# Row sums of a 32 by 512 by 1024 float32 array

A Trainium2 kernel in Tile, and a series of changes to it. Each change is traced through the code, then its result is given.

The 16384 rows are spread over 128 partitions, 128 rows each, and row j of a partition is summed into column j of `sums`. Blocks of 16 rows pass through the three tensors of `bufs`, loaded on `nc.sync`; the load named "first" brings seven of the last sixteen rows ahead, and the other nine come as `six`, `two`, `left` and `right`. `nc.vector` reduces the first seven loads with `vec`, raising `summed`, which gates the loads that reuse a buffer; the remaining rows are shared between `halves` on `nc.vector` and `act` on `nc.scalar`. The last row arrives in two parts, and the sum of `part` is written into the first element of `whole` so that one more `halves` finishes it. Columns 0 to 111 are stored early from `nc.scalar`, and columns 112 to 127 from `nc.sync` after `paired` and `acts` reach their full counts.

## The reference

~~~python
import numpy as np
def setup_inputs():
    batch, seq, dim = 32, 512, 1024
    return {
        "x": np.random.randn(batch, seq, dim).astype(np.float32),
    }
def reference(x: np.ndarray) -> np.ndarray:
    return np.sum(x, axis=-1).astype(np.float32)
import numpy as _np_drawn
_drawn = setup_inputs
def setup_inputs():
    _np_drawn.random.seed(184264718)
    return _drawn()
~~~

## The kernel

This version passes the check below.

~~~python
from contextlib import ExitStack
import concourse.bass as bass
import concourse.tile as tile
from concourse import mybir
from concourse._compat import with_exitstack
def issue_first_load_at_entry(nc):
    main, *rest = nc.main_func.blocks
    SP = mybir.EngineType.SP
    for block in rest:
        insts = list(block.instructions)
        at = next(
            (k for k, i in enumerate(insts) if isinstance(i, mybir.InstDMACopy) and i.engine == SP),
            None,
        )
        if at is None:
            continue
        load = insts.pop(at)
        assert not load.sync_info.on_wait
        block.instructions = insts
        entry = list(main.instructions)
        k = next(k for k, i in enumerate(entry) if isinstance(i, mybir.InstDrain) and i.engine == SP)
        main.instructions = entry[:k] + [load] + entry[k:]
        return
@with_exitstack
def kernel_body(
    ctx: ExitStack,
    tc: tile.TileContext,
    x: bass.AP,
    out: bass.AP,
):
    nc = tc.nc
    nc.at_finalize(issue_first_load_at_entry)
    tc.close()
    tc.compile()
    fp32 = mybir.dt.float32
    P = 128
    batch, seq, dim = x.shape
    rows = batch * seq
    J = rows // P
    BIG = 16
    x_r = x.flatten_outer_dims()
    out_r = out.rearrange("b s -> (b s)")
    ONE = BIG
    TWO = J - ONE
    def region(first, n):
        lo, hi = first * P, (first + n) * P
        return (
            x_r[lo:hi, :].rearrange("(p j) d -> p j d", j=n),
            out_r[lo:hi].rearrange("(p j) -> p j", j=n),
        )
    x_a, out_a = region(0, ONE)
    x_b, out_b = region(ONE, TWO)
    def rows_from(j, n):
        if j < ONE:
            return x_a[:, j : j + n, :]
        return x_b[:, j - ONE : j - ONE + n, :]
    last = J // BIG - 1
    tail = last * BIG
    FIRST = 7
    c, width = 536, 488
    bufs = [
        ctx.enter_context(nc.sbuf_tensor(f"rows_{k}", [P, BIG * dim + 4], fp32))
        for k in range(3)
    ]
    sums = ctx.enter_context(nc.sbuf_tensor("sums", [P, J], fp32))
    unread = [
        ctx.enter_context(nc.psum_tensor(f"unread_{k}", [P, dim], fp32)) for k in range(4)
    ]
    def semaphore(name):
        return ctx.enter_context(nc.semaphore(name=name))
    def block_of(t, a, n):
        return t[:, a * dim : (a + n) * dim].rearrange("p (n d) -> p n d", d=dim)
    def load(dst, src, k):
        sem = semaphore(f"load_{k}")
        nc.sync.dma_start(out=dst, in_=src).then_inc(sem, 16)
        return sem
    summed = semaphore("summed")
    def vec(j, block):
        n = block.shape[1]
        return nc.vector.tensor_reduce(
            out=sums[:, j : j + n],
            in_=block,
            axis=mybir.AxisListType.X,
            op=mybir.AluOpType.add,
        )
    def halves(dst, src):
        n = src.shape[-1] // 2
        return nc.vector.tensor_tensor_reduce(
            out=src[:, :n],
            in0=src[:, :n],
            in1=src[:, n:],
            scale=1.0,
            scalar=0.0,
            op0=mybir.AluOpType.add,
            op1=mybir.AluOpType.add,
            accum_out=dst,
        )
    acts = semaphore("acts")
    n_acts = 0
    def act(j, src, landed=None):
        nonlocal n_acts
        if landed is not None:
            nc.scalar.wait_ge(landed, 16)
        if n_acts >= len(unread):
            nc.scalar.wait_ge(acts, n_acts - len(unread) + 1)
        nc.scalar.activation(
            out=unread[n_acts % len(unread)][:, :],
            in_=src,
            func=mybir.ActivationFunctionType.Copy,
            accum_out=sums[:, j : j + 1],
        ).then_inc(acts, 1)
        n_acts += 1
    t = bufs[0]
    block = block_of(t, 0, FIRST)
    landed = load(block, rows_from(tail, FIRST), "first")
    loads = [(landed, tail, block)]
    for g in range(last):
        t = bufs[(1 + g) % 3]
        if g > 0:
            nc.sync.wait_ge(summed, max(1, g - 1))
        block = block_of(t, 0, BIG)
        loads.append((load(block, rows_from(g * BIG, BIG), g), g * BIG, block))
    a = BIG - 1
    t = bufs[(1 + last) % 3]
    whole = t[:, a * dim + c : BIG * dim + 2]
    part = t[:, a * dim : a * dim + c]
    nc.vector.memset(whole[:, width + 1 :], 0.0)
    for landed, j, block in loads[:-1]:
        nc.vector.wait_ge(landed, 16)
        vec(j, block).then_inc(summed, 1)
    nc.sync.wait_ge(summed, last - 1)
    six = load(block_of(t, FIRST, 6), rows_from(tail + FIRST, 6), "six")
    two = load(block_of(t, FIRST + 6, 2), rows_from(tail + FIRST + 6, 2), "two")
    j = tail + a
    row = rows_from(j, 1)[:, 0, :]
    left = load(part, row[:, :c], "left")
    right = load(whole[:, 1 : width + 1], row[:, c:], "right")
    paired = semaphore("paired")
    pieces = (loads[-1] + (7,), (six, tail + FIRST, block_of(t, FIRST, 6), 2),
              (two, tail + FIRST + 6, block_of(t, FIRST + 6, 2), 1))
    for k, (landed, first, block, n_act) in enumerate(pieces):
        n = block.shape[1]
        nc.vector.wait_ge(landed, 16)
        for q in range(n - n_act):
            op = halves(sums[:, first + q : first + q + 1], block[:, q, :])
            if q == n - n_act - 1:
                op.then_inc(paired, 1)
        for q in range(n - n_act, n):
            act(first + q, block[:, q, :], landed if q == n - n_act else None)
    early = semaphore("early")
    nc.scalar.wait_ge(acts, 7)
    nc.scalar.wait_ge(paired, 1)
    nc.scalar.wait_ge(two, 16)
    nc.scalar.dma_start(out=out_b[:, : TWO - BIG], in_=sums[:, ONE : J - BIG]).then_inc(early, 16)
    nc.scalar.dma_start(out=out_a, in_=sums[:, :ONE]).then_inc(early, 16)
    nc.scalar.wait_ge(early, 32)
    carried = semaphore("carried")
    nc.vector.wait_ge(left, 16)
    halves(whole[:, :1], part).then_inc(carried, 1)
    nc.vector.wait_ge(right, 16)
    nc.vector.wait_ge(carried, 1)
    halves(sums[:, j : j + 1], whole).then_inc(paired, 1)
    stored = semaphore("stored")
    nc.sync.wait_ge(paired, len(pieces) + 1)
    nc.sync.wait_ge(acts, n_acts)
    nc.sync.dma_start(out=out_b[:, TWO - BIG :], in_=sums[:, J - BIG :]).then_inc(stored, 16)
    nc.sync.wait_ge(stored, 16)
_INS = ['x']
_OUTS = [((32, 512), 'float32')]
def kernel(**inputs):
    import numpy as _np
    import concourse.bacc as _bacc
    import concourse.tile as _tile
    from concourse import mybir as _mybir
    from concourse.bass_utils import run_bass_kernel_spmd as _run
    nc = _bacc.Bacc("TRN2", target_bir_lowering=False, num_devices=1)
    arrays, args = {}, []
    for name in _INS:
        a = _np.ascontiguousarray(inputs[name])
        if a.dtype.kind in "iu":
            a = a.astype(_np.int64)
        arrays[f"in_{name}_dram"] = a
        args.append(nc.dram_tensor(f"in_{name}_dram", a.shape, _mybir.dt.from_np(a.dtype), kind="ExternalInput").ap())
    for i, (shape, dtype) in enumerate(_OUTS):
        dt = _mybir.dt.from_np(_np.dtype(dtype))
        args.append(nc.dram_tensor(f"out_{i}_dram", shape, dt, kind="ExternalOutput").ap())
    with _tile.TileContext(nc) as tc:
        kernel_body(tc, *args)
    r = _run(nc, [arrays], core_ids=[0])
    got = tuple(r.results[0][f"out_{i}_dram"] for i in range(len(_OUTS)))
    return got[0]
~~~

## The check

Each version is built for the chip and then run in the instruction-level simulator with its race detector on. The run must end, and the outputs must be finite and agree with the reference within bounds. A version can fail by a data race (a PSUM bank conflict among them), a semaphore race, a deadlock, NaN or inf, wrong values, a read of memory that it has not written, or a refusal by the build. The simulator fills memory that was never written with NaN and refuses most reads of bytes that still belong to an earlier tile. Tile gives a tile its slot at its first write; tiles of one tag take their slots in the order in which the code first writes them, while other ready work may be reordered; a deadlock over slots is found when the kernel is built.

## Change 1, to the kernel above

~~~diff
--- before.py
+++ after.py
@@ -72,7 +72,10 @@
         return t[:, a * dim : (a + n) * dim].rearrange("p (n d) -> p n d", d=dim)
     def load(dst, src, k):
         sem = semaphore(f"load_{k}")
-        nc.sync.dma_start(out=dst, in_=src).then_inc(sem, 16)
+        if k == "first":
+            nc.sync.dma_start(out=dst, in_=src).then_inc(sem, 16)
+        else:
+            nc.gpsimd.dma_start(out=dst, in_=src, single_packet=True).then_inc(sem, 16)
         return sem
     summed = semaphore("summed")
     def vec(j, block):
@@ -116,8 +119,8 @@
     loads = [(landed, tail, block)]
     for g in range(last):
         t = bufs[(1 + g) % 3]
-        if g > 0:
-            nc.sync.wait_ge(summed, max(1, g - 1))
+        if g > 1:
+            nc.gpsimd.wait_ge(summed, g - 1)
         block = block_of(t, 0, BIG)
         loads.append((load(block, rows_from(g * BIG, BIG), g), g * BIG, block))
     a = BIG - 1
@@ -128,7 +131,7 @@
     for landed, j, block in loads[:-1]:
         nc.vector.wait_ge(landed, 16)
         vec(j, block).then_inc(summed, 1)
-    nc.sync.wait_ge(summed, last - 1)
+    nc.gpsimd.wait_ge(summed, last - 1)
     six = load(block_of(t, FIRST, 6), rows_from(tail + FIRST, 6), "six")
     two = load(block_of(t, FIRST + 6, 2), rows_from(tail + FIRST + 6, 2), "two")
     j = tail + a
~~~

The change moves every load but the one named "first" from nc.sync to nc.gpsimd with single_packet=True, and moves the waits on summed there, dropping the one before g = 1. Two things are to be checked: whether each load into a reused buffer of bufs is still held until vec has read that buffer, and whether the first DMA on nc.sync is still the wait-free load that issue_first_load_at_entry moves.

The index `(1 + g) % 3` sends loads g = 0 to 6 to `bufs[1]`, `bufs[2]`, `bufs[0]`, `bufs[1]`, `bufs[2]`, `bufs[0]`, `bufs[1]`, and "first" uses `bufs[0]`. `vec` takes them in list order after `nc.vector.wait_ge(landed, 16)`, so `summed` is 1 when "first" is read and g + 2 when load g is read. On the queue that now issues the loads, g = 2 waits for 1 ("first"), g = 3 for 2 (load 0), g = 4 for 3, g = 5 for 4, g = 6 for 5 (load 3). Load 1 is the first user of `bufs[2]`, and the memset element 16385 lies past its 16384. `nc.gpsimd.wait_ge(summed, last - 1)` asks for 6, the read of load 4, ahead of `six`, `two`, `left` and `right`. Each overwrite follows its read.

`load` keeps `nc.sync.dma_start` for `k == "first"`, and that call precedes the waits on `paired` and `acts` on `nc.sync`. The search therefore finds it first, `on_wait` is empty, and the assertion is satisfied.

Verdict: it passes the check.

Result: the version passed the check.

## Change 2, to the kernel above

~~~diff
--- before.py
+++ after.py
@@ -110,58 +110,61 @@
             accum_out=sums[:, j : j + 1],
         ).then_inc(acts, 1)
         n_acts += 1
-    t = bufs[0]
-    block = block_of(t, 0, FIRST)
-    landed = load(block, rows_from(tail, FIRST), "first")
-    loads = [(landed, tail, block)]
+    loads = []
     for g in range(last):
-        t = bufs[(1 + g) % 3]
-        if g > 0:
-            nc.sync.wait_ge(summed, max(1, g - 1))
+        t = bufs[g % 3]
+        if g == 2:
+            nc.sync.wait_ge(loads[0][0], 16)
+        elif g > 2:
+            nc.sync.wait_ge(summed, g - 2)
         block = block_of(t, 0, BIG)
         loads.append((load(block, rows_from(g * BIG, BIG), g), g * BIG, block))
+    t = bufs[last % 3]
     a = BIG - 1
-    t = bufs[(1 + last) % 3]
+    j = tail + a
     whole = t[:, a * dim + c : BIG * dim + 2]
     part = t[:, a * dim : a * dim + c]
     nc.vector.memset(whole[:, width + 1 :], 0.0)
-    for landed, j, block in loads[:-1]:
+    nc.sync.wait_ge(summed, last - 2)
+    ten = load(block_of(t, 0, 10), rows_from(tail, 10), "ten")
+    four = load(block_of(t, 10, 4), rows_from(tail + 10, 4), "four")
+    line = rows_from(tail + 14, 2).rearrange("p n d -> p (n d)")
+    left = load(t[:, 14 * dim : a * dim + c], line[:, : dim + c], "left")
+    right = load(whole[:, 1 : width + 1], line[:, dim + c :], "right")
+    for landed, first, block in loads[:-1]:
         nc.vector.wait_ge(landed, 16)
-        vec(j, block).then_inc(summed, 1)
-    nc.sync.wait_ge(summed, last - 1)
-    six = load(block_of(t, FIRST, 6), rows_from(tail + FIRST, 6), "six")
-    two = load(block_of(t, FIRST + 6, 2), rows_from(tail + FIRST + 6, 2), "two")
-    j = tail + a
-    row = rows_from(j, 1)[:, 0, :]
-    left = load(part, row[:, :c], "left")
-    right = load(whole[:, 1 : width + 1], row[:, c:], "right")
+        vec(first, block).then_inc(summed, 1)
     paired = semaphore("paired")
-    pieces = (loads[-1] + (7,), (six, tail + FIRST, block_of(t, FIRST, 6), 2),
-              (two, tail + FIRST + 6, block_of(t, FIRST + 6, 2), 1))
-    for k, (landed, first, block, n_act) in enumerate(pieces):
+    landed, first, block = loads[-1]
+    nc.vector.wait_ge(landed, 16)
+    vec(first, block[:, :10, :]).then_inc(paired, 1)
+    for q in range(10, BIG):
+        act(first + q, block[:, q, :], landed if q == 10 else None)
+    pieces = ((ten, tail, block_of(t, 0, 10), 4), (four, tail + 10, block_of(t, 10, 4), 1))
+    for landed, first, block, n_act in pieces:
         n = block.shape[1]
         nc.vector.wait_ge(landed, 16)
         for q in range(n - n_act):
-            op = halves(sums[:, first + q : first + q + 1], block[:, q, :])
-            if q == n - n_act - 1:
-                op.then_inc(paired, 1)
+            halves(sums[:, first + q : first + q + 1], block[:, q, :])
         for q in range(n - n_act, n):
             act(first + q, block[:, q, :], landed if q == n - n_act else None)
+    act(j - 1, block_of(t, 14, 1)[:, 0, :], left)
     early = semaphore("early")
-    nc.scalar.wait_ge(acts, 7)
+    nc.scalar.wait_ge(acts, 6)
     nc.scalar.wait_ge(paired, 1)
-    nc.scalar.wait_ge(two, 16)
+    nc.scalar.wait_ge(left, 16)
     nc.scalar.dma_start(out=out_b[:, : TWO - BIG], in_=sums[:, ONE : J - BIG]).then_inc(early, 16)
     nc.scalar.dma_start(out=out_a, in_=sums[:, :ONE]).then_inc(early, 16)
     nc.scalar.wait_ge(early, 32)
     carried = semaphore("carried")
+    done = semaphore("done")
     nc.vector.wait_ge(left, 16)
     halves(whole[:, :1], part).then_inc(carried, 1)
     nc.vector.wait_ge(right, 16)
     nc.vector.wait_ge(carried, 1)
-    halves(sums[:, j : j + 1], whole).then_inc(paired, 1)
+    halves(sums[:, j : j + 1], whole).then_inc(done, 1)
     stored = semaphore("stored")
-    nc.sync.wait_ge(paired, len(pieces) + 1)
+    nc.sync.wait_ge(done, 1)
     nc.sync.wait_ge(acts, n_acts)
     nc.sync.dma_start(out=out_b[:, TWO - BIG :], in_=sums[:, J - BIG :]).then_inc(stored, 16)
     nc.sync.wait_ge(stored, 16)
~~~

The change drops the "first" load, rotates bufs from g % 3, loads the last sixteen rows as ten, four, left and right, and ends on a new semaphore done. Two things are to be checked: whether the waits on summed hold each load until vec has read the buffer it overwrites, and whether done and acts together cover every write to sums that the last store reads.

The rotation `bufs[g % 3]` sends loads 0 to 6 to buffers 0, 1, 2, 0, 1, 2, 0. `vec` over `loads[:-1]` raises `summed` to g + 1 after load g is read. `nc.sync.wait_ge(summed, g - 2)` makes load 3 wait for 1 (load 0 read), load 4 for 2, load 5 for 3 and load 6 for 4 (load 3 read); loads 0 to 2 meet fresh buffers. The tail goes to `bufs[1]`, last used by load 4, and `nc.sync.wait_ge(summed, last - 2)` asks for 5, the read of load 4. No load overtakes a read.

Columns 112 to 127 are the last store's source. `halves` writes 112 to 117, 122 to 124 and 127; `act` writes 118 to 121, 125 and 126. The acts number 6 + 4 + 1 + 1 = 12, which is the `n_acts` waited for. `done` is raised by the call that writes column 127, last on `nc.vector`. The Trainium skill's page "PSUM — Partial Sum Buffer" states that this queue is strict FIFO and that attached increments fire on completion, so `done` covers the other nine vector writes.

Verdict: it passes the check.

Result: the version passed the check.

## Change 3, on top of change 2

~~~diff
--- before.py
+++ after.py
@@ -56,8 +56,7 @@
         return x_b[:, j - ONE : j - ONE + n, :]
     last = J // BIG - 1
     tail = last * BIG
-    FIRST = 7
-    c, width = 536, 488
+    c, width = 464, 560
     bufs = [
         ctx.enter_context(nc.sbuf_tensor(f"rows_{k}", [P, BIG * dim + 4], fp32))
         for k in range(3)
~~~

The change removes FIRST and sets the split of the last row to c = 464 and width = 560. Two things are to be checked: whether part, whole, the memset element and the left and right loads still tile the row with even lengths for halves, and whether no remaining line of the body uses FIRST.

With `c, width = 464, 560` the two parts add up to 1024. `whole` runs from 15 * 1024 + 464 = 15824 to 16386, which is 562 elements, and `part` from 15360 to 15824, which is 464. `halves` splits them into 281 + 281 and 232 + 232, with nothing left over.

`left` fills 14336 to 15823, 1488 elements, from `line[:, : dim + c]`, also 1488. `right` fills `whole[:, 1 : width + 1]`, elements 15825 to 16384, from the remaining 560 of `line`. `whole[:, width + 1 :]` is the single element 16385, inside the 16388 of the buffer and past the 16384 that the block loads write, so its zero survives. Element 15824 receives the sum of `part` before `whole` is read, ordered by `carried`. Every element of `whole` is written, and the row is covered once.

In the version it starts from, the tail is placed with literals: `block_of(t, 0, 10)`, `block_of(t, 10, 4)`, `rows_from(tail + 14, 2)`. The assignment was the only line holding `FIRST`, so its removal leaves no undefined name.

Verdict: it passes the check.

Result: the version passed the check.

## Change 4, on top of change 1

~~~diff
--- before.py
+++ after.py
@@ -56,13 +56,16 @@
         return x_b[:, j - ONE : j - ONE + n, :]
     last = J // BIG - 1
     tail = last * BIG
-    FIRST = 7
-    c, width = 536, 488
+    FIRST = 8
     bufs = [
-        ctx.enter_context(nc.sbuf_tensor(f"rows_{k}", [P, BIG * dim + 4], fp32))
+        ctx.enter_context(nc.sbuf_tensor(f"rows_{k}", [P, BIG * dim], fp32))
         for k in range(3)
     ]
     sums = ctx.enter_context(nc.sbuf_tensor("sums", [P, J], fp32))
+    SIXTH, EIGHTH = 484, 774
+    ends = ctx.enter_context(
+        nc.sbuf_tensor("ends", [P, 2 * dim - SIXTH - EIGHTH + 4], fp32)
+    )
     unread = [
         ctx.enter_context(nc.psum_tensor(f"unread_{k}", [P, dim], fp32)) for k in range(4)
     ]
@@ -123,48 +126,64 @@
             nc.gpsimd.wait_ge(summed, g - 1)
         block = block_of(t, 0, BIG)
         loads.append((load(block, rows_from(g * BIG, BIG), g), g * BIG, block))
-    a = BIG - 1
+    j = tail + FIRST
     t = bufs[(1 + last) % 3]
-    whole = t[:, a * dim + c : BIG * dim + 2]
-    part = t[:, a * dim : a * dim + c]
-    nc.vector.memset(whole[:, width + 1 :], 0.0)
-    for landed, j, block in loads[:-1]:
+    rows5, left6 = block_of(t, 0, 5), t[:, 5 * dim : 5 * dim + SIXTH]
+    c = 6 * dim
+    row7, left8 = t[:, c : c + dim], t[:, c + dim : c + dim + EIGHTH]
+    six = dim - SIXTH + 2
+    whole6, whole8 = ends[:, :six], ends[:, six:]
+    right6, right8 = whole6[:, 1:-1], whole8[:, 1:-1]
+    nc.vector.memset(ends[:, six - 1 :: whole8.shape[-1]], 0.0)
+    for landed, first, block in loads[:-1]:
         nc.vector.wait_ge(landed, 16)
-        vec(j, block).then_inc(summed, 1)
+        vec(first, block).then_inc(summed, 1)
     nc.gpsimd.wait_ge(summed, last - 1)
-    six = load(block_of(t, FIRST, 6), rows_from(tail + FIRST, 6), "six")
-    two = load(block_of(t, FIRST + 6, 2), rows_from(tail + FIRST + 6, 2), "two")
-    j = tail + a
-    row = rows_from(j, 1)[:, 0, :]
-    left = load(part, row[:, :c], "left")
-    right = load(whole[:, 1 : width + 1], row[:, c:], "right")
+    line = rows_from(j, 8).rearrange("p n d -> p (n d)")
+    runs = ((t[:, : 5 * dim + SIXTH], 0), (t[:, c : c + dim + EIGHTH], 6 * dim),
+            (right6, 5 * dim + SIXTH), (right8, 7 * dim + EIGHTH))
+    five, seventh, sixth, eighth = (
+        load(dst, line[:, at : at + dst.shape[-1]], f"run_{k}")
+        for k, (dst, at) in enumerate(runs)
+    )
+    def sum_of(row):
+        return sums[:, j + row : j + row + 1]
     paired = semaphore("paired")
-    pieces = (loads[-1] + (7,), (six, tail + FIRST, block_of(t, FIRST, 6), 2),
-              (two, tail + FIRST + 6, block_of(t, FIRST + 6, 2), 1))
-    for k, (landed, first, block, n_act) in enumerate(pieces):
-        n = block.shape[1]
-        nc.vector.wait_ge(landed, 16)
-        for q in range(n - n_act):
-            op = halves(sums[:, first + q : first + q + 1], block[:, q, :])
-            if q == n - n_act - 1:
-                op.then_inc(paired, 1)
-        for q in range(n - n_act, n):
-            act(first + q, block[:, q, :], landed if q == n - n_act else None)
+    carried = semaphore("carried")
+    landed, first, block = loads[-1]
+    n_pairs = 10
+    nc.vector.wait_ge(landed, 16)
+    for q in range(n_pairs):
+        op = halves(sums[:, first + q : first + q + 1], block[:, q, :])
+    op.then_inc(paired, 1)
+    for q in range(n_pairs, BIG):
+        act(first + q, block[:, q, :], landed if q == n_pairs else None)
+    n_early = n_acts
+    nc.vector.wait_ge(five, 16)
+    halves(whole6[:, :1], left6).then_inc(carried, 1)
+    for q in range(3):
+        halves(sum_of(q), rows5[:, q, :])
+    for q in range(3, 5):
+        act(j + q, rows5[:, q, :], five if q == 3 else None)
+    act(j + 6, row7, seventh)
     early = semaphore("early")
-    nc.scalar.wait_ge(acts, 7)
+    nc.scalar.wait_ge(acts, n_early)
     nc.scalar.wait_ge(paired, 1)
-    nc.scalar.wait_ge(two, 16)
+    nc.scalar.wait_ge(seventh, 16)
     nc.scalar.dma_start(out=out_b[:, : TWO - BIG], in_=sums[:, ONE : J - BIG]).then_inc(early, 16)
     nc.scalar.dma_start(out=out_a, in_=sums[:, :ONE]).then_inc(early, 16)
     nc.scalar.wait_ge(early, 32)
-    carried = semaphore("carried")
-    nc.vector.wait_ge(left, 16)
-    halves(whole[:, :1], part).then_inc(carried, 1)
-    nc.vector.wait_ge(right, 16)
+    done = semaphore("done")
+    nc.vector.wait_ge(seventh, 16)
+    halves(whole8[:, :1], left8).then_inc(carried, 1)
+    nc.vector.wait_ge(sixth, 16)
     nc.vector.wait_ge(carried, 1)
-    halves(sums[:, j : j + 1], whole).then_inc(paired, 1)
+    halves(sum_of(5), whole6)
+    nc.vector.wait_ge(eighth, 16)
+    nc.vector.wait_ge(carried, 2)
+    halves(sum_of(7), whole8).then_inc(done, 1)
     stored = semaphore("stored")
-    nc.sync.wait_ge(paired, len(pieces) + 1)
+    nc.sync.wait_ge(done, 1)
     nc.sync.wait_ge(acts, n_acts)
     nc.sync.dma_start(out=out_b[:, TWO - BIG :], in_=sums[:, J - BIG :]).then_inc(stored, 16)
     nc.sync.wait_ge(stored, 16)
~~~

The change loads eight rows first, splits the last eight into four runs, and puts the right parts of two rows in a new tensor ends. Two things are to be checked: whether the strided memset on ends zeroes exactly the last element of whole6 and of whole8, and whether the waits on carried, sixth and eighth order each halves call after the data it reads.

The split gives `six` = 1024 - 484 + 2 = 542, so `whole6` is elements 0 to 541 of `ends` and `whole8` is 542 to 793, 252 elements. The slice `ends[:, six - 1 :: whole8.shape[-1]]` starts at 541 with step 252: it names 541 and 793, and the next, 1045, is past 794. Those are the two last elements. `right6` (1 to 540) and `right8` (543 to 792) leave both alone, so the zeros stay.

On `nc.vector`, the wait for `five` precedes `halves(whole6[:, :1], left6)`, which raises `carried` to 1; the wait for `seventh` precedes `halves(whole8[:, :1], left8)`, which raises it to 2. `sum_of(5)` is issued after `sixth` is 16 and `carried` at least 1; `sum_of(7)` after `eighth` is 16 and `carried` at least 2. Each reads a landed right part, its carried element and its zero.

The `sums` columns also close: 112 to 119 by `vec` on "first", 120 to 122, 125 and 127 by `halves`, 123, 124 and 126 by `act`.

Verdict: it passes the check.

Result: the version passed the check.

## Change 5, on top of change 3

~~~diff
--- before.py
+++ after.py
@@ -144,7 +144,9 @@
         n = block.shape[1]
         nc.vector.wait_ge(landed, 16)
         for q in range(n - n_act):
-            halves(sums[:, first + q : first + q + 1], block[:, q, :])
+            op = halves(sums[:, first + q : first + q + 1], block[:, q, :])
+            if q == n - n_act - 1:
+                op.then_inc(paired, 1)
         for q in range(n - n_act, n):
             act(first + q, block[:, q, :], landed if q == n - n_act else None)
     act(j - 1, block_of(t, 14, 1)[:, 0, :], left)
@@ -156,14 +158,13 @@
     nc.scalar.dma_start(out=out_a, in_=sums[:, :ONE]).then_inc(early, 16)
     nc.scalar.wait_ge(early, 32)
     carried = semaphore("carried")
-    done = semaphore("done")
     nc.vector.wait_ge(left, 16)
     halves(whole[:, :1], part).then_inc(carried, 1)
     nc.vector.wait_ge(right, 16)
     nc.vector.wait_ge(carried, 1)
-    halves(sums[:, j : j + 1], whole).then_inc(done, 1)
+    halves(sums[:, j : j + 1], whole).then_inc(paired, 1)
     stored = semaphore("stored")
-    nc.sync.wait_ge(done, 1)
+    nc.sync.wait_ge(paired, len(pieces) + 1)
     nc.sync.wait_ge(acts, n_acts)
     nc.sync.dma_start(out=out_b[:, TWO - BIG :], in_=sums[:, J - BIG :]).then_inc(stored, 16)
     nc.sync.wait_ge(stored, 16)
~~~

The change makes the last halves of each piece increment paired, drops done, and has the final store wait for paired to reach len(pieces) + 1. Two things are to be checked: whether the early store's wait for paired at 1 still covers the sums it reads, and whether the count len(pieces) + 1 is reached only after the halves call on whole has written sums.

On `nc.vector` the first increment of `paired` is `vec(first, block[:, :10, :]).then_inc(paired, 1)`, behind the six `vec` calls for columns 0 to 95. At `paired` = 1 columns 0 to 105 are written, and `nc.scalar.wait_ge(acts, 6)` adds 106 to 111. The early store is covered.

The later increments come from the last `halves` of `ten`, the last `halves` of `four`, and `halves(sums[:, j : j + 1], whole)`. With the `vec` that makes four in all. `pieces` has two entries, so `len(pieces) + 1` is 3, and the third increment belongs to `four`, the write of column 124. After it `nc.vector` still has to wait for `left`, run `halves(whole[:, :1], part)`, wait for `right` and `carried`, and only then write column 127.

`nc.sync.wait_ge(acts, n_acts)` asks for 12 activations; the last of these needs `left`, and none depends on `right` or on that vector write. The final store reads `sums[:, J - BIG :]`, columns 112 to 127, so its read of column 127 is unordered with the write: a data race.

Verdict: it fails with a data race.

Result: the version failed with a data race.

~~~text
RaceCondition: Single-core race (core 0)
READ(sums) without proper synchronization with prior op WRITE(sums) which is DVE instruction #29, but this READ is only synchronized with DVE instructions through #26. The current op is SDMA packets on HWDGE queue of SP (qSPDynamicHW) engines 0,1,2,3,4,5,6,7,8,9,10,11,12,13,14,15 (#11 on engine 0).
Prior Instruction I-160 : DVE TENSOR_TENSOR_REDUCE_ADD_ADD wait:S[carried]>=1 out=[dt.float32@rows_1_set+15824:[[16388, 128], [1, 281]], dt.float32@sums_set+127:[[128, 128], [1, 1]]] in=[dt.float32@rows_1_set+15824:[[16388, 128], [1, 281]], dt.float32@rows_1_set+16105:[[16388, 128], [1, 281]], 0, 1] isa_opcode=174 verify=True op_name=TENSOR_TENSOR_REDUCE_ADD_ADD rd1_en=True subdim=0 shape=CustomDveShape.TTSS imm2=0.0 row=1 perf_max=0 stateful=False 
[cut]
~~~

## Change 6, on top of change 4

~~~diff
--- before.py
+++ after.py
@@ -58,7 +58,7 @@
     tail = last * BIG
     FIRST = 8
     bufs = [
-        ctx.enter_context(nc.sbuf_tensor(f"rows_{k}", [P, BIG * dim], fp32))
+        ctx.enter_context(nc.sbuf_tensor(f"rows_{k}", [P, BIG * dim + 4], fp32))
         for k in range(3)
     ]
     sums = ctx.enter_context(nc.sbuf_tensor("sums", [P, J], fp32))
@@ -177,10 +177,9 @@
     nc.vector.wait_ge(seventh, 16)
     halves(whole8[:, :1], left8).then_inc(carried, 1)
     nc.vector.wait_ge(sixth, 16)
-    nc.vector.wait_ge(carried, 1)
+    nc.vector.wait_ge(carried, 2)
     halves(sum_of(5), whole6)
     nc.vector.wait_ge(eighth, 16)
-    nc.vector.wait_ge(carried, 2)
     halves(sum_of(7), whole8).then_inc(done, 1)
     stored = semaphore("stored")
     nc.sync.wait_ge(done, 1)
~~~

The change widens each tensor of bufs by four elements and replaces the separate waits for carried at 1 and 2 with one wait at 2 before sum_of(5). Two things are to be checked: whether bufs, sums and ends together still fit in a partition, and whether both increments of carried come from halves calls issued before the single wait.

Each tensor of `bufs` becomes 16 * 1024 + 4 = 16388 floats, 65552 bytes in a partition, and three take 196656. `sums` adds 512 bytes and `ends`, with 794 floats, adds 3176, for 200344 in all. The Trainium skill's page "SBUF — State Buffer" gives about 208 KiB usable per partition, 212992 bytes, so the allocation fits. Loads and views still address columns below 16384 of each buffer, and the four extra elements are neither read nor written.

`halves(whole6[:, :1], left6).then_inc(carried, 1)` stands after the wait for `five`, and `halves(whole8[:, :1], left8).then_inc(carried, 1)` after the wait for `seventh`. Both precede `nc.vector.wait_ge(carried, 2)` on the same queue, so the count of 2 is reached without anything behind the wait. Once it passes, the first elements of `whole6` and `whole8` are both written. `sixth` is awaited before `sum_of(5)`, and `nc.vector.wait_ge(eighth, 16)` still stands before `sum_of(7)`, so both right parts have landed when they are read.

Verdict: it passes the check.

Result: the version passed the check.

## Change 7, on top of change 4

~~~diff
--- before.py
+++ after.py
@@ -58,14 +58,10 @@
     tail = last * BIG
     FIRST = 8
     bufs = [
-        ctx.enter_context(nc.sbuf_tensor(f"rows_{k}", [P, BIG * dim], fp32))
+        ctx.enter_context(nc.sbuf_tensor(f"rows_{k}", [P, BIG * dim + 4], fp32))
         for k in range(3)
     ]
     sums = ctx.enter_context(nc.sbuf_tensor("sums", [P, J], fp32))
-    SIXTH, EIGHTH = 484, 774
-    ends = ctx.enter_context(
-        nc.sbuf_tensor("ends", [P, 2 * dim - SIXTH - EIGHTH + 4], fp32)
-    )
     unread = [
         ctx.enter_context(nc.psum_tensor(f"unread_{k}", [P, dim], fp32)) for k in range(4)
     ]
@@ -127,14 +123,17 @@
         block = block_of(t, 0, BIG)
         loads.append((load(block, rows_from(g * BIG, BIG), g), g * BIG, block))
     j = tail + FIRST
+    SIXTH, EIGHTH = 484, 774
     t = bufs[(1 + last) % 3]
+    def right_part(at, n):
+        return t[:, at : at + n + 2], t[:, at + 1 : at + n + 1]
     rows5, left6 = block_of(t, 0, 5), t[:, 5 * dim : 5 * dim + SIXTH]
-    c = 6 * dim
+    c = 7 * dim
     row7, left8 = t[:, c : c + dim], t[:, c + dim : c + dim + EIGHTH]
-    six = dim - SIXTH + 2
-    whole6, whole8 = ends[:, :six], ends[:, six:]
-    right6, right8 = whole6[:, 1:-1], whole8[:, 1:-1]
-    nc.vector.memset(ends[:, six - 1 :: whole8.shape[-1]], 0.0)
+    whole6, right6 = right_part(6 * dim, dim - SIXTH)
+    whole8, right8 = right_part(9 * dim, dim - EIGHTH)
+    zeros = [at * dim + dim - n + 1 for at, n in ((6, SIXTH), (9, EIGHTH))]
+    nc.vector.memset(t[:, zeros[0] : zeros[1] + 1 : zeros[1] - zeros[0]], 0.0)
     for landed, first, block in loads[:-1]:
         nc.vector.wait_ge(landed, 16)
         vec(first, block).then_inc(summed, 1)
@@ -177,10 +176,9 @@
     nc.vector.wait_ge(seventh, 16)
     halves(whole8[:, :1], left8).then_inc(carried, 1)
     nc.vector.wait_ge(sixth, 16)
-    nc.vector.wait_ge(carried, 1)
+    nc.vector.wait_ge(carried, 2)
     halves(sum_of(5), whole6)
     nc.vector.wait_ge(eighth, 16)
-    nc.vector.wait_ge(carried, 2)
     halves(sum_of(7), whole8).then_inc(done, 1)
     stored = semaphore("stored")
     nc.sync.wait_ge(done, 1)
~~~

The change removes ends, places whole6 and whole8 inside t with their zeros set by a strided memset on t, and waits once for carried at 2. Two things are to be checked: whether the regions of the four runs, whole6 and whole8 within t are disjoint, and whether the memset zeros are ordered against the loads into bufs[2] and still there when halves reads them.

Within `t` the runs cover 0 to 5603 and 7168 to 8965, `whole6` covers 6144 to 6685 and `whole8` covers 9216 to 9467. These ranges do not meet, and `zeros` is 6685 and 9467, the last element of each `whole`. The layout of the tail is disjoint.

`t` is `bufs[2]`, and the memset is the first instruction on `nc.vector`. Load g = 1 also writes `bufs[2]`, elements 0 to 16383, which now includes both zeros. `if g > 1:` leaves that load without a wait on `nc.gpsimd`, and the memset raises no semaphore. The two writes of `bufs[2]` have no order between them: a late memset would put zeros into rows that `vec` sums, an early one is overwritten. This is a data race.

A second fault lies behind it. Load g = 4 fills the same range after the memset, and `right6` and `right8` stop short of 6685 and 9467, so `halves` would add stray row data there. The race is met first because load 1 is issued at the start, while `halves` reads those elements at the end.

Verdict: it fails with a data race.

Result: the version failed with a data race.

~~~text
RaceCondition: Single-core race (core 0)
WRITE(rows_2) without proper synchronization with prior op WRITE(rows_2) which is DVE instruction #1, but this WRITE is only synchronized with DVE instructions through #0. The current op is SDMA packets on SWDGE queue 0 (qPoolDynamic) engines 0,1,2,3,4,5,6,7,8,9,10,11,12,13,14,15 (#1 on engine 0).
Prior Instruction I-96 : DVE Memset out=[dt.float32@rows_2_set+6685:[[16388, 128], [2782, 2]]] mode=Const constant=0 
Current Instruction I-85 :  PL DMACopy out=[dt.float32@rows_2_set:[[16388, 128], [1, 16384]]] in=[dt.float32@in_x_dram_set+2097152:[[114688, 128], [1, 16384]]] queue=qPoolDynamic mode=Copy oob_is_err=True cce_op=AluOpType.bypass single_packet=True ant_dge_precooked=False  update:S[load_1]+=16
~~~

## Change 8, on top of change 3

~~~diff
--- before.py
+++ after.py
@@ -144,7 +144,9 @@
         n = block.shape[1]
         nc.vector.wait_ge(landed, 16)
         for q in range(n - n_act):
-            halves(sums[:, first + q : first + q + 1], block[:, q, :])
+            op = halves(sums[:, first + q : first + q + 1], block[:, q, :])
+            if q == n - n_act - 1:
+                op.then_inc(paired, 1)
         for q in range(n - n_act, n):
             act(first + q, block[:, q, :], landed if q == n - n_act else None)
     act(j - 1, block_of(t, 14, 1)[:, 0, :], left)
~~~

The change makes the last halves call of each entry in pieces increment paired, while the final store still waits on done. Two things are to be checked: whether paired first reaches 1 only after vec has written the sums that the early store reads, and whether done still covers every vector write to sums that the final store reads.

`vec(first, block[:, :10, :]).then_inc(paired, 1)` stands on `nc.vector` ahead of the loop over `pieces`, whose two entries now add one increment each. Vector instructions run in strict FIFO order and an attached increment fires on completion, so `paired` takes 1 from `vec`, 2 from `ten` and 3 from `four`. `nc.scalar.wait_ge(paired, 1)` therefore passes only after columns 96 to 105 are written, behind the six `vec` calls for 0 to 95. `nc.scalar.wait_ge(acts, 6)` adds the six activations for 106 to 111. The early store reads columns 0 to 111, all complete.

`halves(sums[:, j : j + 1], whole).then_inc(done, 1)` is the last vector instruction. Before it on that queue stand the six `halves` for 112 to 117, the three for 122 to 124 and the one on `part`, whose `carried` it waits for. `nc.sync.wait_ge(done, 1)` is thus met only after every vector write to columns 112 to 127. `nc.sync.wait_ge(acts, n_acts)` with 12 covers 118 to 121, 125 and 126.

Verdict: it passes the check.

Result: the version passed the check.

## Change 9, on top of change 4

~~~diff
--- before.py
+++ after.py
@@ -177,10 +177,9 @@
     nc.vector.wait_ge(seventh, 16)
     halves(whole8[:, :1], left8).then_inc(carried, 1)
     nc.vector.wait_ge(sixth, 16)
-    nc.vector.wait_ge(carried, 1)
+    nc.vector.wait_ge(carried, 2)
     halves(sum_of(5), whole6)
     nc.vector.wait_ge(eighth, 16)
-    nc.vector.wait_ge(carried, 2)
     halves(sum_of(7), whole8).then_inc(done, 1)
     stored = semaphore("stored")
     nc.sync.wait_ge(done, 1)
~~~

The change waits for carried at 2 before halves(sum_of(5), whole6) and drops the later wait before halves(sum_of(7), whole8). Two things are to be checked: whether both halves calls that increment carried are issued on nc.vector ahead of that wait, and whether the read of whole8 stays ordered after its carried element and after eighth without a wait of its own.

On `nc.vector` the order is: wait for `five`, `halves(whole6[:, :1], left6).then_inc(carried, 1)`, three `halves` on `rows5`, wait for `seventh`, `halves(whole8[:, :1], left8).then_inc(carried, 1)`, wait for `sixth`, then `nc.vector.wait_ge(carried, 2)`. Both increments belong to instructions ahead of the wait, and their inputs come from the loads `five` and `seventh`, which `nc.gpsimd` issues without reference to `carried`. The count reaches 2 and the wait ends.

`halves(sum_of(7), whole8)` comes later on the same strict FIFO queue, so it starts only after that wait has passed, when element 542 of `ends`, the first of `whole8`, is already written. The call between them, `halves(sum_of(5), whole6)`, writes elements 0 to 270 of `ends` and column 125 of `sums`, none of them in `whole8`. `nc.vector.wait_ge(eighth, 16)` still stands directly before the call, so `right8`, elements 543 to 792, has landed, and 793 holds the zero of the memset. All 252 inputs are in place.

Verdict: it passes the check.

Result: the version passed the check.

## Change 10, to the kernel above

~~~diff
--- before.py
+++ after.py
@@ -116,8 +116,8 @@
     loads = [(landed, tail, block)]
     for g in range(last):
         t = bufs[(1 + g) % 3]
-        if g > 0:
-            nc.sync.wait_ge(summed, max(1, g - 1))
+        if g > 1:
+            nc.gpsimd.wait_ge(summed, g - 1)
         block = block_of(t, 0, BIG)
         loads.append((load(block, rows_from(g * BIG, BIG), g), g * BIG, block))
     a = BIG - 1
~~~

The change moves the waits on summed in the load loop from nc.sync to nc.gpsimd and starts them at g = 2, while the loads stay on nc.sync. Two things are to be checked: whether each load of the loop is held until vec has read the buffer of bufs it overwrites, and whether the first nc.sync load still carries no wait for issue_first_load_at_entry.

`load` issues every DMA with `nc.sync.dma_start`. "first" fills elements 0 to 7167 of `bufs[0]`, and loads 0, 1 and 2 go to `bufs[1]`, `bufs[2]` and `bufs[0]`. The waits for `summed` at 1 to 5 now stand on `nc.gpsimd`, so `nc.sync` passes from load 1 straight to load 2. Load 2 writes elements 0 to 16383 of `bufs[0]` with nothing showing that "first" has landed or that `vec` has raised `summed` to 1.

DMAs on one queue start in order, but a later one may finish its write before an earlier one. The two writes of `bufs[0]` are unordered, and load 2 can also replace rows 112 to 118 before `vec` sums them. Loads 3 to 6 are exposed in the same way; load 2 is the first in issue order to reuse a buffer.

"first" is still the first DMA on `nc.sync`, with no wait ahead of it, so the assertion in `issue_first_load_at_entry` is satisfied. Issuing it sooner proves nothing about its landing. `nc.sync.wait_ge(summed, last - 1)` comes after all seven loop loads, and the race stands.

Verdict: it fails with a data race.

Result: the version failed with a data race.

~~~text
RaceCondition: Single-core race (core 0)
WRITE(rows_0) without proper synchronization with prior op WRITE(rows_0) that updates load_first to 16, but this WRITE only waited on load_first >= 0. Both are SDMA packets (numbered per (queue, engine) ring, over the whole run, in the order their producers registered them): prior is packets on HWDGE queue of SP (qSPDynamicHW) engines 0,1,2,3,4,5,6,7,8,9,10,11,12,13,14,15 (#0 on engine 0); current is packets on HWDGE queue of SP (qSPDynamicHW) engines 0,1,2,3,4,5,6,7,8,9,10,11,12,13,14,15 (#3 on engine 0): same ring (engine 0), but no packet from #0 up to (not including) #3 carries DMB or WB,  [cut]
[cut]
~~~

## Change 11, to the kernel above

~~~diff
--- before.py
+++ after.py
@@ -142,19 +142,19 @@
         n = block.shape[1]
         nc.vector.wait_ge(landed, 16)
         for q in range(n - n_act):
-            op = halves(sums[:, first + q : first + q + 1], block[:, q, :])
-            if q == n - n_act - 1:
-                op.then_inc(paired, 1)
+            halves(sums[:, first + q : first + q + 1], block[:, q, :])
         for q in range(n - n_act, n):
             act(first + q, block[:, q, :], landed if q == n - n_act else None)
+    act(j - 1, block_of(t, 14, 1)[:, 0, :], left)
     early = semaphore("early")
-    nc.scalar.wait_ge(acts, 7)
+    nc.scalar.wait_ge(acts, 6)
     nc.scalar.wait_ge(paired, 1)
-    nc.scalar.wait_ge(two, 16)
+    nc.scalar.wait_ge(left, 16)
     nc.scalar.dma_start(out=out_b[:, : TWO - BIG], in_=sums[:, ONE : J - BIG]).then_inc(early, 16)
     nc.scalar.dma_start(out=out_a, in_=sums[:, :ONE]).then_inc(early, 16)
     nc.scalar.wait_ge(early, 32)
     carried = semaphore("carried")
+    done = semaphore("done")
     nc.vector.wait_ge(left, 16)
     halves(whole[:, :1], part).then_inc(carried, 1)
     nc.vector.wait_ge(right, 16)
~~~

The change removes the paired increments from the loop over pieces, adds an act on row j - 1 after left, alters the early store's waits, and creates a semaphore done. Two things are to be checked: whether the row read by act(j - 1, ...) has landed and is intact, and whether paired can reach the values that nc.scalar and nc.sync wait for.

`two` brings rows 125 and 126 into rows 13 and 14 of `t`, and `nc.scalar` waits for it in the loop. `halves` takes only row 13 of that piece, and `left` and `right` fill row 15 and the element past it. The row read by `act(j - 1, ...)` has landed and is intact.

One increment of `paired` is left, on `halves(sums[:, j : j + 1], whole)`. It meets the wait for 1 on `nc.scalar`, but `nc.sync` waits for `len(pieces) + 1` = 4, a deadlock.

A third place is met sooner. The pieces issue 7 + 2 + 1 = 10 activations, and the tenth already writes column 125 + 1 = 126. The added call is the eleventh and writes column j - 1 = 126 again, while its wait in `act` asks for `acts` at 10 - 4 + 1 = 7. The tenth write is not covered by 7, so two writes of one column race. Both carry the same sum, so this overlap alone would not alter a value on the chip. The detector meets it while the queues still move; the deadlock shows only when nothing can advance.

Verdict: it fails with a data race.

Result: the version failed with a data race.

~~~text
RaceCondition: Single-core race (core 0)
WRITE(sums) without proper synchronization with prior op WRITE(sums) which is Activation instruction #10, but this WRITE is only synchronized with Activation instructions through #7.
Prior Instruction I-152 : ACT Activation wait:S[acts]>=6 out=[dt.float32@unread_1_set:[[1024, 128], [1, 1024]], dt.float32@sums_set+126:[[128, 128], [1, 1]]] in=[dt.float32@rows_2_set+14336:[[16388, 128], [1, 1024]], 0, 1, 0] func=ActivationFunctionType.Copy  update:S[acts]++1
Current Instruction I-155 : ACT Activation wait:S[acts]>=7 out=[dt.float32@unread_2_set:[[1024, 128], [1, 1024]], dt.float32@sums_set+126:[[128, 128], [1, 1]]] in=[dt.float32@rows_2_set+14336:[[16388, 128], [1, 1024]], 0, 1, 0] func=ActivationFunctionType.Copy  update:S[acts]++1
~~~

## Change 12, to the kernel above

~~~diff
--- before.py
+++ after.py
@@ -110,18 +110,18 @@
             accum_out=sums[:, j : j + 1],
         ).then_inc(acts, 1)
         n_acts += 1
-    t = bufs[0]
-    block = block_of(t, 0, FIRST)
-    landed = load(block, rows_from(tail, FIRST), "first")
-    loads = [(landed, tail, block)]
+    loads = []
     for g in range(last):
-        t = bufs[(1 + g) % 3]
-        if g > 0:
-            nc.sync.wait_ge(summed, max(1, g - 1))
+        t = bufs[g % 3]
+        if g == 2:
+            nc.sync.wait_ge(loads[0][0], 16)
+        elif g > 2:
+            nc.sync.wait_ge(summed, g - 2)
         block = block_of(t, 0, BIG)
         loads.append((load(block, rows_from(g * BIG, BIG), g), g * BIG, block))
+    t = bufs[last % 3]
     a = BIG - 1
-    t = bufs[(1 + last) % 3]
+    j = tail + a
     whole = t[:, a * dim + c : BIG * dim + 2]
     part = t[:, a * dim : a * dim + c]
     nc.vector.memset(whole[:, width + 1 :], 0.0)
~~~

The change drops the "first" load, starts the rotation of bufs at g % 3 with new waits in the loop, and sets t to bufs[last % 3]. Two things are to be checked: whether every column of sums from tail onward is still loaded, summed and written before the final store, and whether the new waits hold each load until its buffer has been read.

`six` still loads rows from `tail + FIRST` = 119, six of them; `two` loads 125 and 126, and `left` and `right` load 127. Rows 112 to 118 were brought by "first" alone and summed by the `vec` call for its entry in `loads`. With `loads = []` that entry is gone: `vec` over `loads[:-1]` writes columns 0 to 95, the entry `loads[-1] + (7,)` writes 96 to 111, and the tail writes 119 to 127. Columns 112 to 118 of `sums` receive no write.

The new waits are sufficient. Loads 0 to 2 use fresh buffers, and loads 3 to 6 wait for `summed` at 1 to 4, the reads of loads 0 to 3. `six` follows the wait for 6, which the six `vec` calls supply, and its buffer `bufs[1]` was last read at 5.

`paired` still reaches 3 + 1 = 4 and `acts` reaches 10, so the final store is issued. It reads `sums[:, J - BIG :]`, columns 112 to 127, of which the first seven were never written.

Verdict: it reads memory that it has not written, or goes out of bounds.

Result: the version read memory that it had not written, or went out of bounds.

~~~text
RuntimeError: Attempt to read data for sbuf tensor sums (id: 9) accessed memory that's partially uninitialized
~~~
